# A change to a kernel

A Trainium2 kernel in raw Bass. Each change is traced through the code before it is run; then its result is given, and at the end why.

## The inputs

From the reference program:

~~~python
D_MODEL = 2048
BATCH = 1
SEQ = 256
DEPTH = 2
MIX_WIDTH = 2048
CONV_WIDTH = 1024
CONV_KERNEL = 31
MOBA_HEADS = 8
MOBA_HEAD_DIM = 128
MOBA_WIDTH = MOBA_HEADS * MOBA_HEAD_DIM
MOBA_BLOCK = 256
MOBA_TOPK = 3
MOBA_QCHUNK = 32
EVEN_IN = 3 * CONV_WIDTH + 4 * MOBA_WIDTH
DSA_HEADS = 16
DSA_HEAD_DIM = 128
DSA_WIDTH = DSA_HEADS * DSA_HEAD_DIM
Q_LORA = 512
KV_LORA = 256
IDX_HEADS = 16
IDX_DIM = 64
DSA_TOPK_MAX = 256
DSA_QCHUNK = 128
ODD_IN = Q_LORA + KV_LORA + IDX_DIM + IDX_HEADS + DSA_WIDTH
N_EVEN = (DEPTH + 1) // 2
N_ODD = DEPTH // 2
EPS = 1e-6
DEPTH_2 = 1
N_DN_HEADS = 8
DN_HEAD_DIM = 128
DN_WIDTH = N_DN_HEADS * DN_HEAD_DIM
N_FOURIER_GROUPS = 8
FOURIER_GROUP_DIM = 128
FOURIER_WIDTH = N_FOURIER_GROUPS * FOURIER_GROUP_DIM
CONV_WIDTH_2 = 5
CHUNK = 64
D_FF = 4 * D_MODEL
N_BRANCHES = 2
SPLIT_SIZES = (DN_WIDTH, DN_WIDTH, DN_WIDTH, DN_WIDTH, FOURIER_WIDTH, 4 * N_DN_HEADS, N_BRANCHES * D_MODEL)
IN_WIDTH = int(sum(SPLIT_SIZES))
def setup_inputs(seed=0):
    out = dict(first_inputs(seed))
    for name, value in second_inputs(seed + 1).items():
        if name != "x":
            out[name + "_2"] = value
    return out
def setup_inputs(seed=0):
    import zlib
    import numpy as np
    out = dict(_drawn_inputs(seed))
    spreads = {}
    factors = {'even_norm': 7.755,
     'even_b_glu': 8.0,
     'even_b_dw': 6.25,
     'even_conv_ln_g': 8.0,
     'even_conv_ln_b': 8.0,
     'even_b_pw': 7.255,
     'odd_norm': 4.294,
     'odd_q_norm': 5.846,
     'odd_kv_norm': 8.0,
     'odd_ik_ln_g': 5.805,
     'odd_ik_ln_b': 6.809,
     'g_mix_2': 4.341,
     'g_dn_head_2': 22.498,
     'g_mlp_2': 12.021,
     'g_final_2': 8.425}
    for name, (base, spread) in spreads.items():
        noise = np.random.default_rng([zlib.crc32(name.encode()), seed]).standard_normal(out[name].shape)
        drawn = base * np.exp(spread * noise) if base else spread * noise
        out[name] = jnp.asarray(drawn.astype(out[name].dtype))
    for name, factor in factors.items():
        out[name] = (out[name] * factor).astype(out[name].dtype)
    return out
~~~

## The kernel

This version passes the check below. Parts that the changes do not touch are left out, as marked.

~~~python
from contextlib import ExitStack
from itertools import count
import numpy as np
import concourse.bass as bass
from concourse import mybir
F32 = mybir.dt.float32
F32R = mybir.dt.float32r
BF16 = mybir.dt.bfloat16
ALU = mybir.AluOpType
ACT = mybir.ActivationFunctionType
AX = mybir.AxisListType
P = 128
T = 256
TT = T // P
D = 2048
DC = D // P
EPS = 1e-6
CW = 1024
TAPS = 31
HE, DH = 8, 128
# ... lines 21 to 24 left out
HN = 8
# ... lines 26 to 34 left out
    at = 0
# ... lines 36 to 87 left out
    def __init__(self, sem, names, first=0):
        self.sem = sem
# ... lines 90 to 94 left out
    def at(self, name, r=0):
        return r * self.n + (self.index[name] + 1 + self.first)
    def done(self, r):
        return r * self.n + self.first
def four1(v):
    return v.rearrange("p (n i) -> p n i", n=4)
# ... lines 101 to 129 left out
def build(nc, t, out):
    ctx = ExitStack()
    with ctx:
# ... lines 133 to 137 left out
        def steps(name, names):
            return Steps(sem(name), names)
# ... lines 140 to 153 left out
        ident = sb("ident", [P, P])
        ones = sb("ones", [P, P])
        eps = sb("eps", [P, 1])
        one = sb("one", [P, 1])
# ... lines 158 to 161 left out
        nst = sb("nst", [P, 42])
        by_row = sb("by_row", [P, T])
        dsc = sb("dsc", [P, 8, 2, TT, HN])
# ... lines 165 to 168 left out
        own = own5[:].rearrange("p a b -> p (a b)")
# ... lines 170 to 179 left out
        ps = ctx.enter_context(nc.psum_tensor("ps", [P, 4, 512], F32))
# ... lines 181 to 195 left out
        bld = sem("bld")
# ... lines 197 to 227 left out
        ln_act = steps("ln_act", ["root"] + [f"silu{c}" for c in range(8)] + [f"hi{s}" for s in range(4)])
# ... lines 229 to 233 left out
        at_act = [steps(f"at_act{w}", ["p0", "p1", "n0", "n1", "ohi"]) for w in range(2)]
        at_dve = [steps(f"at_dve{w}", ["mask", "least", "rsum", "ptc", "gate", "olo"]) for w in range(2)]
        at_mask = steps("at_mask", ["m0", "m1", "low0", "low1"])
# ... lines 237 to 241 left out
        od_dve = steps("od_dve", ["cqr", "cq0", "cq1", "bn0", "bn1", "ag0", "ag1", "r2", "iw0", "iw1", "ikr", "ikrr", "ikn0", "ikn1", "ikn2", "ikn3", "kvr",
# ... lines 243 to 247 left out
        da_act = [steps(f"da_act{w}", ["p0", "p1", "n0", "n1", "ohi"]) for w in range(2)]
        da_pe = [steps(f"da_pe{w}", ["s", "pt", "o"]) for w in range(2)]
        da_dve = [steps(f"da_dve{w}", ["mask", "least", "rsum", "ptc", "gate", "olo"]) for w in range(2)]
        mk_dve = steps("mk_dve", ["a", "b", "c", "s", "same", "neg", "nth", "which", "pick0", "pick"])
        sc_pe = steps("sc_pe", ["feat", "scal", "cum"])
        sc_act = steps("sc_act", ["whi", "ea", "b0", "b1", "e", "ln", "eg", "er"])
        sc_dve = steps("sc_dve", ["wlo", "feat", "a0", "a1", "neg", "abs", "pos", "sp", "nea", "g0", "g1", "gc", "rem", "ne"])
        fo_act = steps("fo_act", ["ab0", "ab", "odd", "hi"])
        fo_pe = steps("fo_pe", ["ab", "o"])
# ... lines 257 to 269 stand in the diff
        mx_hi = steps("mx_hi", ["hi"])
        ml_dve = rounds("ml_dve", ["sq", "hi", "lo"])
        gains = z[:, 0:8, :].rearrange("p a b -> p (a b)")
        rest, root, recip = nst[:, 10:12], nst[:, 12:14], nst[:, 14:16]
        sq_sum, sq_sum2 = nst[:, 0:8], nst[:, 16:24]
        r1, r2 = nst[:, 36:38], nst[:, 40:42]
        r_pairs = stat[:, 62:64]
        def late(r, c):
            return a[:, (c + 8) % DC] if r == 1 else a[:, c] if r in (0, 2) else b[:, c]
# ... lines 279 to 296 left out
        o_part = [(v[:, P:2 * P], v[:, 2 * P:4 * P]) for v in o_flat]
        o_turn = [v.rearrange("p a b -> p (a b)")[:, 0:3 * P] for v in o_pt]
        def four(v):
            return v.rearrange("p a (c i) -> p (a c) i", c=2)
        class Way:
            def __init__(self, w, two, both):
                self.w = w
                self.x_ps, self.y_ps = ps[:, 2 * w, :], ps[:, 2 * w + 1, :]
# ... lines 305 to 311 stand in the diff
                self.tu = both.rearrange("p (m n) -> p m n", m=8)
                self.rhs = both
                self.t, self.u = self.tu[:, 0:4, :], self.tu[:, 4:8, :]
                self.v_dec = self.t
                self.m = self.v_new = four(two[6])
                self.x = four(two[7])
                self.inv = own[:, 64 * w:64 * w + 64].rearrange("p (n i) -> p n i", n=4)
                self.prod = own[:, 128 + 64 * w:192 + 64 * w].rearrange("p (n i) -> p n i", n=4)
                self.norm = stat[:, 32 + 8 * w:40 + 8 * w]
# ... lines 321 to 324 left out
        BETA, GG, GC, EG, REM, ER, NEG, AA = range(8)
# ... lines 326 to 347 left out
        def _(sp):
# ... lines 349 to 394 left out
            for k, names in enumerate((("dt_bias_fwd_2", "dt_bias_bwd_2"), ("a_log_fwd_2", "a_log_bwd_2"))):
                for d, name in enumerate(names):
                    sp.dma_start(dtb[:, k, d * HN:(d + 1) * HN],
                                 t[name].rearrange("(a n) -> a n", a=1).broadcast_to([P, HN])).then_inc(small_in, 16)
# ... lines 399 to 495 left out
        def _(act):
            for n in range(2):
                for q in range(TT):
                    act.dma_start(x[:, q, _block(n)], t["x"][q * P:(q + 1) * P, _block(n)]).then_inc(x_in[n], 16)
                if n == 0:
                    act.dma_start(ident[:], t["c_ident"]).then_inc(ident_in, 16)
            def hi(u, slot, first=False):
# ... lines 503 to 505 left out
                nc.scalar.activation(w_hi[:, slot], raw[:, slot], ACT.Copy).then_inc(hi_done, 1)
            def his(u0, n):
                s0 = u0 % SLOTS
                assert n % SLOTS == 0
                with act.Fori(0, n // SLOTS) as i:
                    for s in range(SLOTS):
# ... lines 512 to 514 left out
                        nc.scalar.activation(w_hi[:, slot], raw[:, slot], ACT.Copy).then_inc(hi_done, 1)
# ... lines 516 to 518 left out
            def preload(n):
                if n:
                    act.wait_ge(preloaded, n)
                nc.scalar.activation(nst[:, 39:40], eps[:, 0:1], ACT.Sqrt).then_inc(preloaded, 1)
# ... lines 523 to 531 left out
            def roots_of(r, qs=range(TT)):
                act.wait_ge(nm_rs.sem, nm_rs.at("rest", r))
                for q in qs:
                    act.wait_ge(nm_sq.sem, nm_sq.at(f"s{NB - 1}{q}", r))
                    nc.scalar.activation(root[:, q:q + 1], sq_sum[:, 2 * (NB - 1) + q:2 * (NB - 1) + q + 1], ACT.Sqrt,
                                         bias=rest[:, q:q + 1], scale=1.0 / D).then_inc(nm_rt.sem, 1)
            def upper_of(r, n):
                for j in range(4):
# ... lines 540 to 542 left out
                    nc.scalar.activation(late(r, c)[:, 0, :], ps[:, 2 * (n % 2) + j // 2, (j % 2) * T:(j % 2 + 1) * T], ACT.Copy,
                                         scale=vec[:, g:g + 1]).then_inc(nm_hi.sem, 1)
# ... lines 545 to 561 left out
            act.wait_ge(bld, 3)
# ... lines 563 to 568 left out
            for n in range(NB):
# ... lines 570 to 573 left out
                nc.scalar.activation(scr[:, 0, :], x[:, 0, _block(n)], ACT.Square, accum_out=sq_sum[:, n:n + 1]).then_inc(op_act.sem, 1)
            act.wait_ge(op_dve.sem, op_dve.at("m1"))
            nc.scalar.activation(root, nst[:, 24:26], ACT.Sqrt, bias=eps[:, 0:1]).then_inc(op_act.sem, 1)
            def prime(n):
                if n:
                    act.wait_ge(primed, n)
                nc.scalar.activation(nst[:, 38:39], eps[:, 0:1], ACT.Exp).then_inc(primed, 1)
# ... lines 581 to 583 left out
            def gates(i):
                act.wait_ge(group_free, 2 * i + 2)
                act.wait_ge(tp_ev, 1)
                for y in range(2):
                    gate, row = z[:, Z_AGT + 2 * i + y, :], ROWS["even_b_glu"] + 8 + 2 * i + y
                    nc.scalar.activation(gate, gate, ACT.Sigmoid, bias=vec[:, row:row + 1]).then_inc(cv_act.sem, 1)
# ... lines 590 to 596 left out
            nc.scalar.activation(bn_root, bn_two.rearrange("p (q s) -> p s q", s=2)[:, 1, :], ACT.Sqrt, bias=eps[:, 0:1]).then_inc(ln_act.sem, 1)
            his_up(78, 80)
            act.wait_ge(ln_pe.sem, ln_pe.at("t2"))
            for c in range(8):
                part = ps[:, c // 2, (c % 2) * T:(c % 2 + 1) * T]
                g, h = ROWS["even_conv_ln_g"] + c, ROWS["even_conv_ln_b"] + c
                nc.scalar.activation(part, part, ACT.Silu, bias=vec[:, h:h + 1], scale=vec[:, g:g + 1]).then_inc(ln_act.sem, 1)
# ... lines 604 to 606 left out
            for s in range(4):
                act.wait_ge(ln_act.sem, ln_act.at(f"silu{2 * s + 1}"))
                nc.scalar.activation(b[:, 2 * s:2 * s + 2, 0, :], ps[:, s, :].rearrange("p (k n) -> p k n", k=2), ACT.Copy).then_inc(ln_act.sem, 1)
            done_to = 82
            for r, first in enumerate(E_ROUNDS):
# ... lines 612 to 619 left out
                for w in range(2):
                    act.wait_ge(at_dve[w].sem, at_dve[w].at("rsum", r))
                    for q in range(TT):
                        nc.scalar.activation(e_part[w][q], e_part[w][q], ACT.Copy,
                                             scale=stat[:, 8 * w + 6 + q:8 * w + 7 + q]).then_inc(at_act[w].sem, 1)
# ... lines 625 to 636 left out
                def pointwise(g):
                    bank = 2 * ((PW_G + g) % 2)
                    act.wait_ge(pw_dve.sem, pw_dve.at("g1", g))
                    nc.scalar.activation(a[:, 2 * g:2 * g + 2, 0, :], lin_ps[:, bank:bank + 2, 0:T], ACT.Copy).then_inc(pw_act.sem, 1)
                if r == 3:
                    pointwise(0)
                for w in range(2):
                    act.wait_ge(at_dve[w].sem, at_dve[w].at("gate", r))
                    nc.scalar.activation(b[:, 8 + 2 * r + w, 0, :], ps[:, 2 * w, 0:T], ACT.Copy).then_inc(at_act[w].sem, 1)
# ... lines 646 to 659 left out
            def roots(dst, sums, n):
                nc.scalar.activation(dst, sums, ACT.Sqrt, bias=eps[:, 0:1], scale=1.0 / n).then_inc(od_act.sem, 1)
            his_to(8, 10)
            act.wait_ge(gt_pe.sem, gt_pe.at("rows"))
            nc.scalar.activation(by_row[:], ps[:, 3, 0:T], ACT.Copy).then_inc(gt_act.sem, 1)
            act.wait_ge(unit_used, OU["cq"] + 8)
            act.wait_ge(nm_rs.sem, nm_rs.at("rn1", 1))
            for q in range(TT):
                nc.scalar.activation(z[:, 40 + 2 * q:42 + 2 * q, :].rearrange("p a n -> p (a n)"), lin_ps[:, q, :], ACT.Square,
                                     scale=recip[:, q:q + 1], accum_out=stat[:, 16 + q:17 + q]).then_inc(od_act.sem, 1)
# ... lines 670 to 678 left out
            act.wait_ge(od_dve.sem, od_dve.at("r2"))
            for q in range(TT):
                nc.scalar.activation(stat[:, 40 + q:41 + q], stat[:, 37 + 2 * q:38 + 2 * q], ACT.Sqrt, scale=stat[:, 50 + q:51 + q],
                                     bias=eps[:, 0:1]).then_inc(od_act.sem, 1)
            his_to(19, 20)
            for c in range(6):
# ... lines 685 to 688 left out
                nc.scalar.activation(b[:, (CQ + c) if c < 4 else (CKV + c - 4), 0, :], ps[:, c // 2, (c % 2) * T:(c % 2 + 1) * T], ACT.Copy,
                                     scale=vec[:, g:g + 1]).then_inc(od_act.sem, 1)
# ... lines 691 to 706 left out
            for r in range(8):
# ... lines 708 to 710 left out
                if r in (0, 1, 3):
# ... lines 712 to 715 left out
                    nc.scalar.activation(raw[:, u % SLOTS], lin_ps[:, 2 * (g % 2):2 * (g % 2) + 2, :].rearrange("p m n -> p (m n)"),
                                         ACT.Copy).then_inc(group_free, 1)
# ... lines 718 to 725 left out
                for w in range(2):
                    act.wait_ge(da_dve[w].sem, da_dve[w].at("rsum", r))
                    for q in range(TT):
                        nc.scalar.activation(o_part[w][q], o_part[w][q], ACT.Copy,
                                             scale=stat[:, 8 * w + 6 + q:8 * w + 7 + q]).then_inc(da_act[w].sem, 1)
# ... lines 731 to 734 left out
                for w in range(2):
                    h = 2 * r + w
                    act.wait_ge(da_dve[w].sem, da_dve[w].at("gate", r))
                    nc.scalar.activation(b[:, h, 0, :], ps[:, 2 * w, 0:T], ACT.Copy).then_inc(da_act[w].sem, 1)
# ... lines 739 to 760 left out
            for j in range(6, 32):
# ... lines 762 to 768 left out
                if j == 11:
                    for w in range(2):
                        act.wait_ge(da_dve[w].sem, da_dve[w].at("olo", HO // 2 - 1))
                    act.dma_start(gains, t["final_norm"].rearrange("(a n) -> a n", a=1).broadcast_to([P, D])).then_inc(gain_in, 16)
# ... lines 773 to 782 left out
            for q in range(TT):
# ... lines 784 to 792 left out
                nc.scalar.activation(root[:, q:q + 1], sq_sum2[:, 2 * (NB - 1) + q:2 * (NB - 1) + q + 1], ACT.Sqrt,
                                     bias=rest[:, q:q + 1], scale=1.0 / D).then_inc(nm_rt.sem, 1)
# ... lines 795 to 797 left out
            nc.scalar.activation(nst[:, 34:36], nst[:, 32:34], ACT.Sqrt).then_inc(mg_sq.sem, 1)
# ... lines 799 to 804 left out
            nc.scalar.activation(sc_w[:, :, 0, :], scw.rearrange("p (c n) -> p c n", c=DC), ACT.Copy).then_inc(sc_act.sem, 1)
# ... lines 806 to 811 left out
            for g in range(FG):
# ... lines 813 to 815 left out
                for q in range(TT):
                    nc.scalar.activation(z[:, 48 + q, :], ps[:, 2, q * T:(q + 1) * T], ACT.Copy, scale=r_pairs[:, q:q + 1]).then_inc(fo_act.sem, 1)
# ... lines 818 to 824 left out
                if g == 1:
                    act.wait_ge(sc_act.sem, sc_act.at("e"))
                    nc.scalar.activation(stat[:, 0:32], stat[:, 0:32], ACT.Ln, bias=one[:, 0:1]).then_inc(sc_act.sem, 1)
                unit_hi(2 * g + 5)
                act.wait_ge(fo_pe.sem, fo_pe.at("o", g))
                nc.scalar.activation(z[:, Z_DFT + 3, 0:P], ps[:, 3, P:2 * P], ACT.Copy).then_inc(fo_act.sem, 1)
                act.wait_ge(fo_dve.sem, fo_dve.at("diff", g))
                nc.scalar.activation(b[:, 8 + g, 0, :], ps[:, 3, T:2 * T], ACT.Copy).then_inc(fo_act.sem, 1)
                if g == 0:
                    act.wait_ge(sc_dve.sem, sc_dve.at("abs"))
                    nc.scalar.activation(stat[:, 0:32], stat[:, 0:32], ACT.Exp, scale=-1.0).then_inc(sc_act.sem, 1)
                if g == 5:
                    act.wait_ge(sc_dve.sem, sc_dve.at("rem"))
                    nc.scalar.activation(flat(dsc[:, EG]), flat(dsc[:, GC]), ACT.Exp).then_inc(sc_act.sem, 1)
                    nc.scalar.activation(flat(dsc[:, ER]), flat(dsc[:, REM]), ACT.Exp).then_inc(sc_act.sem, 1)
            for p in range(PAIRS):
# ... lines 841 to 844 left out
                def from_pe(w, name):
                    act.wait_ge(dn_pe[w.w].sem, dn_pe[w.w].at(name, p))
                def from_dve(w, name):
                    act.wait_ge(dn_dve[w.w].sem, dn_dve[w.w].at(name, p))
                def silus(w):
                    own = dn_act[w.w]
                    from_dve(w, f"cv1{NT - 1}")
                    nc.scalar.activation(w.feat.rearrange("p a n -> p (a n)"), w.x_ps, ACT.Silu).then_inc(own.sem, 1)
                    from_dve(w, f"cv2{NT - 1}")
                    nc.scalar.activation(w.v_feat, w.y_ps[:, 0:T], ACT.Silu).then_inc(own.sem, 1)
                def norms(w):
                    own = dn_act[w.w]
                    from_pe(w, "tr1")
# ... lines 858 to 870 stand in the diff
                def keep_m(w):
                    from_dve(w, "mm4")
                    nc.scalar.activation(w.m.rearrange("p a n -> p (a n)"), w.y_ps, ACT.Copy).then_inc(dn_act[w.w].sem, 1)
                def turned(w):
                    from_pe(w, "tr3")
                    halves_ = w.rhs.rearrange("p (a n) -> p a n", a=4)
                    nc.scalar.activation(halves_[:, 0:4:3, :], w.y_ps.rearrange("p (a n) -> p a n", a=2), ACT.Copy).then_inc(dn_act[w.w].sem, 1)
                def level(w, name):
                    from_pe(w, name)
                    nc.scalar.activation(w.x.rearrange("p a n -> p (a n)"), w.x_ps, ACT.Copy).then_inc(dn_act[w.w].sem, 1)
                def states(w):
                    from_pe(w, "s")
                    nc.scalar.activation(w.x[:, 0:2, :].rearrange("p a n -> p (a n)"), w.y_ps[:, 0:T], ACT.Copy).then_inc(dn_act[w.w].sem, 1)
                def from_state(w):
                    from_pe(w, "qs")
                    for d in range(2):
                        nc.scalar.activation(w.x[:, 2 + 1 - d, :], w.y_ps[:, d * P:(d + 1) * P], ACT.Copy,
                                             scale=dsc[:, EG, d, 1 - d, 2 * p + w.w:2 * p + w.w + 1]).then_inc(dn_act[w.w].sem, 1)
                def out_norms(w):
                    own = dn_act[w.w]
                    from_dve(w, "o")
                    for c in range(TT):
# ... lines 893 to 899 stand in the diff
                one_way, other = ways
                if p:
                    fill(3)
                else:
                    act.wait_ge(bld, 4)
                fill(4)
                silus(one_way)
                act.wait_ge(group_free, FILL_G + 4 * p - 3)
                dz = z[:, Z_DZ + 2 * p:Z_DZ + 2 * p + 2, :]
                nc.scalar.activation(dz, dz, ACT.Silu).then_inc(dz_act.sem, 1)
                fill(5, 6)
                silus(other)
                fill(7)
# ... lines 913 to 921 stand in the diff
                fill(12)
                keep_m(one_way)
                fill(13, 14)
                keep_m(other)
                for n in range(15, 21):
                    fill(n)
                    if p == PAIRS - 1 and n < 19:
                        act.wait_ge(group_free, FILL_G + 24)
                        gate = z[:, 8 * (n - 15):8 * (n - 15) + 6, :]
                        nc.scalar.activation(gate, gate, ACT.Sigmoid).then_inc(mx_act.sem, 1)
                turned(one_way)
                fill(21)
                turned(other)
# ... lines 935 to 951 left out
            def mixed(i):
                for n in range(4):
# ... lines 954 to 956 left out
                    nc.scalar.activation(w_hi[:, n], raw[:, n], ACT.Copy).then_inc(hi_done, 1)
                act.wait_ge(mx_dve.sem, mx_dve.at("sum", i))
                nc.scalar.activation(a[:, bass.ds(i * 2, 2), 0, :], lin_ps[:, bank:bank + 2, T:2 * T], ACT.Copy).then_inc(mx_hi.sem, 1)
# ... lines 960 to 966 left out
            act.dma_start(gains, t["g_final_2"].rearrange("(a n) -> a n", a=1).broadcast_to([P, D])).then_inc(gain_in, 16)
# ... lines 968 to 976 left out
                added_squares(1, 4, g0, NB - 1, (q,))
                roots_of(4, (q,))
            act.wait_ge(nm_rs.sem, nm_rs.at("rn1", 4))
            for n in range(2):
                act.wait_ge(group_free, g0 + n + 1)
                nc.scalar.activation(x[:, 1, _block(n)], x[:, 1, _block(n)], ACT.Copy, scale=recip[:, 1:2]).then_inc(fin_done[1], 1)
        @block.vector
        def _(dve):
# ... lines 985 to 991 stand in the diff
                nc.vector.tensor_copy(dst, src).then_inc(tp_ev, 1)
            def rest_of(r):
                for q in range(TT):
                    dve.wait_ge(nm_sq.sem, nm_sq.at(f"s{NB - 2}{q}", r))
                nc.vector.tensor_reduce(nst[:, 24:26], sq_sum.rearrange("p (n q) -> p q n", q=TT)[:, :, 0:NB - 1], AX.X,
                                        ALU.add).then_inc(nm_red.sem, 1)
                dve.wait_ge(nm_red.sem, nm_red.at("red", r))
                nc.vector.tensor_scalar(rest, nst[:, 24:26], 1.0 / D, EPS, ALU.mult, ALU.add).then_inc(nm_rs.sem, 1)
            def reciprocals(r, q):
                dve.wait_ge(nm_rt.sem, nm_rt.at(f"root{q}", r))
                nc.vector.reciprocal(recip[:, q:q + 1], root[:, q:q + 1]).then_inc(nm_rs.sem, 1)
# ... lines 1003 to 1013 left out
            def to_x(name, r=None, scale=None, own_scale=None):
                u0, g0 = OUTS[name]
                for n in range(NB):
# ... lines 1017 to 1019 left out
                    for q in range(TT):
                        xs, acc = x[:, q, _block(n)], lin_ps[:, 2 * ((g0 + n) % 2) + q, :]
                        by = own_scale if own_scale is not None else scale
# ... lines 1023 to 1069 left out
            nc.vector.tensor_scalar(nst[:, 24:25], stat[:, 26:27], 1.0 / D, None, ALU.mult).then_inc(own, 1)
# ... lines 1071 to 1074 left out
            dve.wait_ge(op_act.sem, op_act.at("root"))
            nc.vector.reciprocal(recip, root).then_inc(own, 1)
# ... lines 1077 to 1079 left out
            def even_out(g):
# ... lines 1081 to 1086 left out
                else:
                    both = lin_ps[:, bank:bank + 2, :].rearrange("p m (s n) -> p m s n", s=2)
                    nc.vector.tensor_tensor(both, both, by_row[:].unsqueeze(1).unsqueeze(1).broadcast_to([P, 2, 2, T]), ALU.mult).then_inc(ev_dve.sem, 1)
# ... lines 1090 to 1133 left out
            dve.wait_ge(ln_act.sem, ln_act.at("root"))
            nc.vector.reciprocal(bn_rec, bn_root).then_inc(ln_dve.sem, 1)
# ... lines 1136 to 1160 left out
            def e_sums(r, w):
                dve.wait_ge(at_act[w].sem, at_act[w].at("p1", r))
                nc.vector.reciprocal(stat[:, 8 * w + 6:8 * w + 8], stat[:, 8 * w + 4:8 * w + 6]).then_inc(at_dve[w].sem, 1)
# ... lines 1164 to 1184 left out
                dve.wait_ge(pw_act.sem, pw_act.at("hi", g))
# ... lines 1186 to 1216 left out
            def gate_out(n):
# ... lines 1218 to 1221 left out
                nc.vector.tensor_tensor(both, both, by_row[:].unsqueeze(1).unsqueeze(1).broadcast_to([P, 2, 2, T]), ALU.mult).then_inc(gt_dve.sem, 1)
# ... lines 1223 to 1247 left out
            nc.vector.reciprocal(stat[:, 44:46], stat[:, 20:22]).then_inc(own, 1)
# ... lines 1249 to 1264 left out
            nc.vector.reciprocal(stat[:, 42:44], stat[:, 40:42]).then_inc(own, 1)
# ... lines 1266 to 1274 left out
            nc.vector.reciprocal(stat[:, 46:48], stat[:, 22:24]).then_inc(own, 1)
# ... lines 1276 to 1351 left out
            def head_sums(r, w):
                dve.wait_ge(da_act[w].sem, da_act[w].at("p1", r))
                nc.vector.reciprocal(stat[:, 8 * w + 6:8 * w + 8], stat[:, 8 * w + 4:8 * w + 6]).then_inc(da_dve[w].sem, 1)
# ... lines 1355 to 1393 left out
            def rests():
# ... lines 1395 to 1399 left out
                dve.wait_ge(nm_red.sem, nm_red.at("red", 2))
                nc.vector.tensor_scalar(nst[:, 28:30], nst[:, 24:26], 1.0 / D, EPS, ALU.mult, ALU.add).then_inc(mg_rs.sem, 1)
                nc.vector.tensor_scalar(nst[:, 30:32], nst[:, 26:28], 1.0 / D, None, ALU.mult).then_inc(mg_rs.sem, 1)
            def rest_of_both(q):
                dve.wait_ge(mg_rs.sem, mg_rs.at("c2"))
                nc.vector.scalar_tensor_tensor(out=nst[:, 32 + q:33 + q], in0=sq_sum[:, 2 * (NB - 1) + q:2 * (NB - 1) + q + 1], scalar=1.0 / D,
                                               in1=nst[:, 28 + q:29 + q], op0=ALU.mult, op1=ALU.add).then_inc(mg_rs.sem, 1)
# ... lines 1407 to 1417 left out
            nc.vector.reciprocal(r1, nst[:, 34:36]).then_inc(mg_rs.sem, 1)
# ... lines 1419 to 1440 left out
            nc.vector.tensor_tensor(same, same, ident[:], ALU.add).then_inc(mk, 1)
            nc.vector.tensor_scalar(in_block, in_block, -1.0, None, ALU.mult).then_inc(mk, 1)
            nc.vector.tensor_reduce(nth, ident[:].rearrange("p (b i) -> p i b", i=BASE), AX.X, ALU.add).then_inc(mk, 1)
            four_out(2)
            nc.vector.tensor_reduce(which, ident[:].rearrange("p (b i) -> p b i", i=BASE), AX.X, ALU.add).then_inc(mk, 1)
            nc.vector.tensor_scalar(pick, ident[0:64, 0:32], 1.0, None, ALU.mult).then_inc(mk, 1)
            dve.wait_ge(mk, done("pick0"))
            nc.vector.tensor_tensor(pick, pick, ident[0:64, 32:64], ALU.add).then_inc(mk, 1)
            four_out(3)
            soft = stat[:, 0:32]
            dve.wait_ge(sc_pe.sem, sc_pe.at("feat"))
            dve.wait_ge(hs_dve.sem, hs_dve.at("rows"))
            nc.vector.tensor_tensor(sc_feat.rearrange("p (s n) -> p s n", s=2), ps[0:64, 0, :].rearrange("p (s n) -> p s n", s=2),
                                    by_row[0:64, :].unsqueeze(1).broadcast_to([64, 2, T]), ALU.mult).then_inc(sc_dve.sem, 1)
# ... lines 1455 to 1460 left out
            nc.vector.tensor_scalar(flat(dsc[:, NEG]), aa, -1.0, None, ALU.mult).then_inc(sc_dve.sem, 1)
            dve.wait_ge(sc_dve.sem, sc_dve.at("neg"))
            nc.vector.tensor_tensor(soft, flat(dsc[:, NEG]), aa, ALU.max).then_inc(sc_dve.sem, 1)
# ... lines 1464 to 1483 left out
            for g in range(FG):
# ... lines 1485 to 1487 left out
                dve.wait_ge(fo_act.sem, fo_act.at("hi", g))
# ... lines 1489 to 1491 left out
                if g == 4:
                    dve.wait_ge(sc_pe.sem, sc_pe.at("cum"))
                    nc.vector.tensor_copy(flat(dsc[:, GC]), ps[:, 0, 0:32]).then_inc(sc_dve.sem, 1)
                    nc.vector.tensor_copy(flat(dsc[:, REM]), ps[:, 0, 32:64]).then_inc(sc_dve.sem, 1)
                if g == 6:
                    dve.wait_ge(sc_act.sem, sc_act.at("er"))
                    nc.vector.tensor_scalar(flat(dsc[:, NEG]), flat(dsc[:, EG]), -1.0, None, ALU.mult).then_inc(sc_dve.sem, 1)
                if g % 2:
                    group_out(g // 2 - 4)
            two = lambda v: v.rearrange("p (c i) -> p c i", c=2).unsqueeze(1).broadcast_to([P, 2, 2, P])
            dc = lambda v: v.rearrange("p (d c) i -> p d c i", d=2)
            for p in range(PAIRS):
                def from_pe(w, name):
                    dve.wait_ge(dn_pe[w.w].sem, dn_pe[w.w].at(name, p))
                def from_act(w, name):
                    dve.wait_ge(dn_act[w.w].sem, dn_act[w.w].at(name, p))
                def after(w, name):
                    dve.wait_ge(dn_dve[w.w].sem, dn_dve[w.w].at(name, p))
                def per(n, w):
                    h = 2 * p + w.w
                    return dsc[:, n, :, :, h:h + 1].rearrange("p d c h -> p (d c) h").broadcast_to([P, 4, P])
                def col(n, d, c, w):
                    h = 2 * p + w.w
                    return dsc[:, n, d, c, h:h + 1]
                def conv(w):
# ... lines 1517 to 1520 left out
                    acc = (w.x_ps[:, 0:T], w.x_ps[:, T:2 * T], w.y_ps[:, 0:T])
                    tap = lambda k, y: vec[:, h + ROWS["conv_w_2"] + 24 * k + 8 * y:h + ROWS["conv_w_2"] + 24 * k + 8 * y + 1]
                    for y in range(3):
                        nc.vector.tensor_scalar(acc[y], src[y], tap(2, y), None, ALU.mult).then_inc(own, 1)
                    for n, (k, o0, i0, m) in enumerate(((0, 2, 0, T - 2), (1, 1, 0, T - 1), (3, 0, 1, T - 1), (4, 0, 2, T - 2))):
                        for y in range(3):
                            after(w, f"cv{y}{n}")
                            nc.vector.scalar_tensor_tensor(out=acc[y][:, o0:o0 + m], in0=src[y][:, i0:i0 + m], scalar=tap(k, y),
# ... lines 1529 to 1540 stand in the diff
                    nc.vector.tensor_tensor(y, y, per(GC, w), ALU.subtract).then_inc(own, 1)
                    after(w, "dsub")
                    nc.vector.scalar_tensor_tensor(out=y, in0=y, scalar=0.0, in1=dmask[:], op0=ALU.min, op1=ALU.add).then_inc(own, 1)
# ... lines 1544 to 1549 stand in the diff
                                                       in1=w.decay[:, n, :], op0=ALU.mult, op1=ALU.mult).then_inc(own, 1)
                    nc.vector.tensor_tensor(dc(w.qk), two(w.x_ps[:, T:2 * T]), dc(w.decay), ALU.mult).then_inc(own, 1)
                    after(w, "m3")
                    nc.vector.tensor_tensor(dc(w.x), dc(y), in_block.unsqueeze(2).broadcast_to([P, 2, 2, P]), ALU.mult).then_inc(own, 1)
                    after(w, "qk")
                    nc.vector.tensor_tensor(dc(w.mm4), dc(y), lmask[:, 4].unsqueeze(2).broadcast_to([P, 2, 2, P]), ALU.mult).then_inc(own, 1)
                    after(w, "blk")
                    sums = w.x_ps[:, 0:64].rearrange("p (n i) -> p n i", n=4)
                    nc.vector.tensor_reduce(sums, w.x.rearrange("p n (b i) -> p n i b", i=BASE), AX.X, ALU.add).then_inc(own, 1)
                    after(w, "red")
                    nc.vector.tensor_tensor(sums, sums, nth.unsqueeze(1).broadcast_to([P, 4, BASE]), ALU.add).then_inc(own, 1)
                    after(w, "dl")
                    rhs = w.rhs.rearrange("p (d c o q) -> p d c o q", d=2, c=2, o=BASE)
                    wide = [P, 2, BASE, BASE]
                    nc.vector.tensor_tensor(rhs[:, 0], sums[:, 0:2, :].unsqueeze(3).broadcast_to(wide),
                                            nth.unsqueeze(1).unsqueeze(1).broadcast_to(wide), ALU.mult).then_inc(own, 1)
                    nc.vector.tensor_tensor(rhs[:, 1], sums[:, 2:4, :].unsqueeze(2).broadcast_to(wide),
                                            nth.unsqueeze(2).unsqueeze(1).broadcast_to(wide), ALU.mult).then_inc(own, 1)
                def substitution(w):
                    own = dn_dve[w.w].sem
                    coef = w.xy_ps.rearrange("p (n o q) -> p n o q", n=4, o=BASE)
                    from_pe(w, "mby")
                    for n in range(1, BASE):
                        after(w, f"su{n - 1}" if n > 1 else "one")
                        nc.vector.tensor_tensor(w.prod[:, :, 0:n + 1], coef[:, :, n, 0:n + 1], w.inv[:, :, 0:n + 1], ALU.mult).then_inc(own, 1)
                        after(w, f"pr{n}")
                        nc.vector.tensor_reduce(w.inv[:, :, n:n + 1], w.prod[:, :, 0:n + 1], AX.X, ALU.add).then_inc(own, 1)
                    after(w, f"su{BASE - 1}")
                    part = w.x_ps[:, 0:64].rearrange("p (n i) -> p n i", n=4)
                    nc.vector.tensor_scalar(part, w.inv, 1.0, None, ALU.mult).then_inc(own, 1)
                    after(w, "cp")
                    wide = [P, 2, P // BASE, BASE]
                    for d, at in ((0, 4), (1, 2)):
                        nc.vector.tensor_tensor(w.tu[:, at:at + 2, :].rearrange("p c (b i) -> p c b i", i=BASE),
                                                part[:, 2 * d:2 * d + 2, :].unsqueeze(2).broadcast_to(wide),
                                                which.unsqueeze(2).unsqueeze(1).broadcast_to(wide), ALU.mult).then_inc(own, 1)
# ... lines 1586 to 1600 left out
                def level6(w):
                    from_pe(w, "tu6")
                    for d in range(2):
                        rows, cols = slice(64 * d, 64 * d + 64), slice(64 - 64 * d, P - 64 * d)
                        part = w.u[rows, 2 * d:2 * d + 2, cols]
                        nc.vector.tensor_tensor(part, part, four1(w.y_ps)[rows, 2 * d:2 * d + 2, cols], ALU.subtract).then_inc(dn_dve[w.w].sem, 1)
                def first_values(w):
                    own, x = dn_dve[w.w].sem, four1(w.x_ps)
                    from_pe(w, "y1")
                    for d in range(2):
                        nc.vector.tensor_scalar(w.v_dec[:, d, :], x[:, d, :], col(BETA, d, d, w), col(ER, d, d, w), ALU.mult, ALU.mult).then_inc(own, 1)
                    for d in range(2):
                        nc.vector.tensor_scalar(w.v_new[:, 2 * d + d, :], x[:, d, :], col(BETA, d, d, w), None, ALU.mult).then_inc(own, 1)
                def rests(w):
                    from_pe(w, "ks")
                    for d in range(2):
                        nc.vector.scalar_tensor_tensor(out=w.r[:, d, :], in0=four1(w.x_ps)[:, d, :], scalar=col(NEG, d, 1 - d, w),
                                                       in1=w.tok[:, 2 + 1 - d, :], op0=ALU.mult, op1=ALU.add).then_inc(dn_dve[w.w].sem, 1)
# ... lines 1619 to 1628 left out
                def normed_out(w):
                    own = dn_dve[w.w].sem
                    from_act(w, "oroot")
                    nc.vector.reciprocal(w.norm[:, 4:6], w.norm[:, 2:4]).then_inc(own, 1)
# ... lines 1633 to 1641 left out
                def lower(w):
                    from_act(w, "hi")
                    bh = b[:, 2 * p + w.w, :, :]
                    nc.vector.tensor_tensor(bh[:, 1, :], w.x_ps[:, 0:T], bh[:, 0, :].bitcast(F32), ALU.subtract).then_inc(dn_dve[w.w].sem, 1)
# ... lines 1646 to 1655 left out
                for w in ways:
                    nc.vector.tensor_reduce(w.inv, nth.unsqueeze(1).broadcast_to([P, 4, BASE]).unsqueeze(3), AX.X, ALU.add).then_inc(dn_dve[w.w].sem, 1)
# ... lines 1658 to 1698 left out
                    dve.wait_ge(mx_hi.sem, mx_hi.at("hi", r))
# ... lines 1700 to 1707 left out
            dve.wait_ge(mg_rs.sem, mg_rs.at("r1"))
            to_x("w_o_2", 3, scale=r1)
            dve.wait_ge(nm_rs.sem, nm_rs.at("rn1", 3))
            nc.vector.tensor_tensor(r2, recip, recip, ALU.mult).then_inc(sq_dve.sem, 1)
            for ph in range(4):
# ... lines 1713 to 1727 left out
                        dve.wait_ge(ml_dve.sem, ml_dve.at("hi", r))
                        nc.vector.tensor_tensor(bb[:, :, 1, :], tm2, bb[:, :, 0, :].bitcast(F32), ALU.subtract).then_inc(ml_dve.sem, 1)
                if ph == 0:
                    dve.wait_ge(sq_dve.sem, sq_dve.at("r2"))
# ... lines 1732 to 1746 left out
        def _(pe):
# ... lines 1748 to 1786 left out
            def product(u, g, parity, q, n, slot, src, k0, wait, free, ks=range(UK)):
# ... lines 1788 to 1860 left out
            nc.tensor.transpose(lin_ps[:, 2, 0:DC], pk[0:DC, 0:P], ident[0:DC, 0:DC]).then_inc(op_pe.sem, 1)
# ... lines 1862 to 1867 left out
            pe.wait_ge(bld, 3)
            of_a = lambda c: a[:, c]
            of_b = lambda c: b[:, c]
            for g in range(16):
                for q in range(4):
# ... lines 1873 to 1877 left out
                    if g == 1 and q == 3:
                        pe.wait_ge(op_dve.sem, op_dve.at("rn"))
# ... lines 1880 to 1926 left out
            def e_turned(r):
                for w in range(2):
                    pe.wait_ge(at_act[w].sem, at_act[w].at("n1", r))
# ... lines 1930 to 2081 left out
            def scores(r):
                for w in range(2):
                    h = 2 * r + w
                    qk = (h // 4) % 2
# ... lines 2086 to 2094 left out
            def probs_turned(r):
                for w in range(2):
                    pe.wait_ge(da_act[w].sem, da_act[w].at("n1", r))
# ... lines 2098 to 2161 left out
            pe.wait_ge(sc_dve.sem, sc_dve.at("feat"))
# ... lines 2163 to 2169 left out
            for g in range(FG):
# ... lines 2171 to 2186 left out
                if g == 3:
                    pe.wait_ge(sc_dve.sem, sc_dve.at("g1"))
                    for n in range(4):
                        d = n % 2
                        m = nc.tensor.matmul(ps[:, 0, 16 * n:16 * n + 16], tri[:, n, :], flat(dsc[:, GG])[:, 16 * d:16 * d + 16], start=True, stop=True)
                    m.then_inc(sc_pe.sem, 1)
            blk = lambda v, n: v[:, n * P:(n + 1) * P]
            for p in range(PAIRS):
# ... lines 2195 to 2199 left out
                def from_act(w, name):
                    pe.wait_ge(dn_act[w.w].sem, dn_act[w.w].at(name, p))
                def from_dve(w, name):
                    pe.wait_ge(dn_dve[w.w].sem, dn_dve[w.w].at(name, p))
                def to_tokens(w):
                    from_act(w, "sv")
                    for n in range(4):
                        nc.tensor.transpose(blk(w.x_ps, n), blk(w.feat[:, n // 2, :], n % 2), ident[:])
# ... lines 2208 to 2220 stand in the diff
                    for n in range(4):
                        m = nc.tensor.matmul(blk(w.y_ps, n), dsc[:, GG, n // 2, n % 2, h:h + 1].broadcast_to([P, P]), tri[:, n // 2, :],
# ... lines 2223 to 2229 stand in the diff
                                                 start=True, stop=True)
                    m.then_inc(dn_pe[w.w].sem, 1)
                def spread(w):
                    from_dve(w, "r1")
                    nc.tensor.matmul(w.x_ps, same, w.rhs[:, 0:512], start=True, stop=True).then_inc(dn_pe[w.w].sem, 1)
                    from_act(w, "mc")
                    nc.tensor.matmul(w.y_ps, same, w.rhs[:, 512:1024], start=True, stop=True).then_inc(dn_pe[w.w].sem, 1)
                def turn(w):
                    from_dve(w, "ex1")
                    for n, at in enumerate((4, 5, 2, 3)):
                        m = nc.tensor.transpose(blk(w.y_ps, n), w.tu[:, at, :], ident[:])
                    m.then_inc(dn_pe[w.w].sem, 1)
# ... lines 2242 to 2244 left out
                def level(l, ready):
                    for w in ways:
                        if l == 4:
                            from_act(w, "tt")
                        else:
                            from_dve(w, ready)
                        for n in range(4):
                            for k, o in squares(l, n):
                                m = nc.tensor.matmul(w.x_ps[o, P * n + k.start:P * n + k.stop], (w.mm4 if l == 4 else w.m)[k, n, o], w.t[k, n, k],
                                                     start=True, stop=True)
                        m.then_inc(dn_pe[w.w].sem, 1)
                    fill(1)
                    for w in ways:
                        from_act(w, f"x{l}")
                        for n in range(4):
                            if l < 6:
                                for k, o in squares(l, n):
                                    nc.tensor.matmul(w.x_ps[k, P * n + k.start:P * n + k.stop], w.u[k, n, k], w.x[k, n, k], start=True, stop=True)
                            for k, o in squares(l, n):
                                m = nc.tensor.matmul(w.y_ps[k, P * n + o.start:P * n + o.stop], w.x[o, n, k], w.u[o, n, o], start=True, stop=True)
                        m.then_inc(dn_pe[w.w].sem, 1)
                def first_solve(w):
                    from_dve(w, "u61")
                    for d in range(2):
                        m = nc.tensor.matmul(blk(w.x_ps, d), w.u[:, 3 * d, :], w.tok[:, 2 + d, :], start=True, stop=True)
                    m.then_inc(dn_pe[w.w].sem, 1)
                def states(w):
                    from_dve(w, "vd1")
                    for d in range(2):
                        m = nc.tensor.matmul(blk(w.y_ps, d), w.tok[:, d, :], w.v_dec[:, d, :], start=True, stop=True)
                    m.then_inc(dn_pe[w.w].sem, 1)
                def from_state(w):
                    from_act(w, "s")
                    from_dve(w, "v11")
                    for y, bank in ((1, w.x_ps), (0, w.y_ps)):
                        for d in range(2):
                            m = nc.tensor.matmul(blk(bank, d), blk(w.feat[:, y, :], 1 - d), w.x[:, d, :], start=True, stop=True)
                        m.then_inc(dn_pe[w.w].sem, 1)
                def second_solve(w):
                    from_dve(w, "rb")
                    for d in range(2):
                        m = nc.tensor.matmul(blk(w.x_ps, d), w.u[:, 2 * d + 1 - d, :], w.r[:, d, :], start=True, stop=True)
                    m.then_inc(dn_pe[w.w].sem, 1)
                def outputs(w):
                    from_dve(w, "v21")
                    from_act(w, "qs1")
                    for c in range(TT):
                        for d in range(2):
                            m = nc.tensor.matmul(blk(w.y_ps, c), w.qk[:, 2 * d + c, :], w.v_new[:, 2 * d + c, :], start=(d == 0), stop=(d == 1))
                    m.then_inc(dn_pe[w.w].sem, 1)
                def outputs_turned(w):
                    from_dve(w, "on")
                    for c in range(TT):
                        m = nc.tensor.transpose(blk(w.x_ps, c), w.u[:, c, :], ident[:])
                    m.then_inc(dn_pe[w.w].sem, 1)
                one_way, other = ways
                fill(7)
                to_tokens(one_way)
# ... lines 2303 to 2312 stand in the diff
                fill(9)
                spread(one_way)
                spread(other)
                fill(12)
                turn(one_way)
                turn(other)
                fill(1)
                for l, ready, n in ((4, None, 2), (5, "u4", 2), (6, "l53", 1)):
# ... lines 2321 to 2351 left out
def _tables():
# ... lines 2353 to 2366 left out
    scale = (T * P) ** -0.5
# ... lines 2368 to 2391 left out
~~~

## The check

Each version is built for the chip and then run in the instruction-level simulator with its race detector on. The run must end, and the outputs must be finite and agree with the reference within bounds. A version can fail by a data race, a semaphore race, a deadlock, NaN or inf, wrong values, a read of memory that it has not written, or a refusal by the build. The simulator fills memory that was never written with NaN and refuses most reads of bytes that still belong to an earlier tile. The race detector takes semaphore waits and drains, with what follows from them, as order. Queue order serves between TensorE's matmuls and transposes, except in the row-tile case below; on another engine it does not order a compute instruction's write after an earlier compute instruction's read, whatever the distance. It also counts as data races, when nothing orders them, two engines on one PSUM bank and 32-partition quadrant, reads included; two matmuls from different row tiles of one tiling mode into one bank and quadrant; and two Pool instructions in which different Q7 cores both read or both write the same 16 partitions, the cores being counted from each operand's start partition. A wait on an engine's compute instruction covers its earlier compute instructions. Most reads of SBUF or PSUM bytes last written under another tensor's name are refused, padding included.

## Change 1, to the kernel above

~~~diff
--- before.py
+++ after.py
@@ -257,13 +257,13 @@
         fo_dve = steps("fo_dve", ["sum", "diff", "lo"])
         dz_act = steps("dz_act", ["silu"])
         dn_dve = [steps(f"dn_dve{w}", [f"cv{y}{k}" for k in range(NT) for y in range(3)]
-                        + ["one", "rn", "qs", "ks", "dsub", "dmin", "m0", "m1", "m2", "m3", "qk", "blk", "mm4", "red", "dl", "r0", "r1"]
+                        + ["one", "ks", "rn", "dsub", "dmin", "m0", "m1", "m2", "m3", "qk", "blk", "mm4", "red", "dl", "r0", "r1"]
                         + [y for n in range(1, BASE) for y in (f"pr{n}", f"su{n}")] + ["cp", "ex0", "ex1", "t4", "u4"]
                         + [f"l5{n}" for n in range(4)] + ["u60", "u61", "vd0", "vd1", "v10", "v11", "ra", "rb", "v20", "v21",
                                                           "o", "orn", "on", "ot", "lo"]) for w in range(2)]
-        dn_act = [steps(f"dn_act{w}", ["sqk", "sv", "n0", "n1", "n2", "n3", "vt", "rootq", "root", "feat", "exp", "mc", "tt", "x4", "x5", "x6",
-                                       "s", "qs0", "qs1", "os0", "os1", "oroot", "hi"]) for w in range(2)]
-        dn_pe = [steps(f"dn_pe{w}", ["tr1", "tr2", "gc", "gram", "mbx", "mby", "tr3", "x4", "tu4", "x5", "tu5", "x6", "tu6",
+        dn_act = [steps(f"dn_act{w}", ["sqk", "sv", "n0", "n1", "n2", "n3", "root", "vt0", "vt", "r2", "be0", "be", "qe", "exp", "mc", "tt", "x4", "x5", "x6",
+                                       "s", "qs0", "qs1", "os0", "os1", "oroot0", "oroot", "hi"]) for w in range(2)]
+        dn_pe = [steps(f"dn_pe{w}", ["tr1", "gc", "gram", "mbx", "mby", "tr3", "x4", "tu4", "x5", "tu5", "x6", "tu6",
                                      "y1", "s", "ks", "qs", "y2", "o", "ot"]) for w in range(2)]
         mx_act = steps("mx_act", ["sig0", "sig1", "sig2", "sig3", "late"])
         mx_dve = steps("mx_dve", ["dng", "frg", "both", "sum"])
@@ -305,7 +305,7 @@
                 self.xy_ps = ps[:, 2 * w:2 * w + 2, :].rearrange("p a n -> p (a n)")
                 self.feat = two[0]
                 self.tok = four(two[1])
-                self.q_tok, self.v_feat = two[2][:, 0, :], two[2][:, 1, :]
+                self.v_feat = two[2][:, 1, :]
                 self.qk = four(two[2])
                 self.decay = self.mm4 = four(two[3])
                 self.r = self.decay
@@ -858,13 +858,22 @@
                     for n in range(4):
                         nc.scalar.activation(w.decay[:, n, :], w.x_ps[:, n * P:(n + 1) * P], ACT.Square,
                                              accum_out=w.norm[:, n:n + 1]).then_inc(own.sem, 1)
-                    nc.scalar.activation(w.tok[:, 2:4, :].rearrange("p a n -> p (a n)"), w.y_ps[:, 0:T], ACT.Copy).then_inc(own.sem, 1)
                     act.wait_ge(own.sem, own.at("n3", p))
-                    nc.scalar.activation(w.norm[:, 4:6], w.norm[:, 0:2], ACT.Sqrt, bias=nst[:, 8:9], scale=float(DH)).then_inc(own.sem, 1)
-                    nc.scalar.activation(w.norm[:, 6:8], w.norm[:, 2:4], ACT.Sqrt, bias=eps[:, 0:1]).then_inc(own.sem, 1)
-                def feats(w):
-                    from_pe(w, "tr2")
-                    nc.scalar.activation(w.feat.rearrange("p a n -> p (a n)"), w.x_ps, ACT.Copy).then_inc(dn_act[w.w].sem, 1)
+                    nc.scalar.activation(w.norm[:, 4:6], w.norm[:, 2:4], ACT.Sqrt, bias=eps[:, 0:1]).then_inc(own.sem, 1)
+                    act.wait_ge(own.sem, own.at("root", p))
+                    for c in range(TT):
+                        nc.scalar.activation(w.tok[:, 2 + c, :], w.y_ps[:, c * P:(c + 1) * P], ACT.Copy,
+                                             scale=w.norm[:, 4 + c:5 + c]).then_inc(own.sem, 1)
+                def betas(w):
+                    own, h = dn_act[w.w], 2 * p + w.w
+                    from_dve(w, "rn")
+                    nc.scalar.activation(w.norm[:, 6:8], w.norm[:, 6:8], ACT.Square).then_inc(own.sem, 1)
+                    act.wait_ge(own.sem, own.at("r2", p))
+                    for c in range(TT):
+                        beta = dsc[:, BETA, :, c, h]
+                        nc.scalar.activation(beta, beta, ACT.Copy, scale=w.norm[:, 6 + c:7 + c]).then_inc(own.sem, 1)
+                    act.wait_ge(own.sem, own.at("be", p))
+                    nc.scalar.activation(w.norm[:, 6:8], w.norm[:, 0:2], ACT.Identity, bias=nst[:, 9:10], scale=DH * EPS).then_inc(own.sem, 1)
                 def decays(w):
                     from_dve(w, "dmin")
                     nc.scalar.activation(w.decay.rearrange("p a n -> p (a n)"), w.y_ps, ACT.Exp).then_inc(dn_act[w.w].sem, 1)
@@ -893,7 +902,9 @@
                         nc.scalar.activation(w.v_dec[:, c, :], w.y_ps[:, c * P:(c + 1) * P], ACT.Square,
                                              accum_out=w.norm[:, c:c + 1]).then_inc(own.sem, 1)
                     act.wait_ge(own.sem, own.at("os1", p))
-                    nc.scalar.activation(w.norm[:, 2:4], w.norm[:, 0:2], ACT.Sqrt, bias=eps[:, 0:1], scale=1.0 / P).then_inc(own.sem, 1)
+                    for c in range(TT):
+                        nc.scalar.activation(w.norm[:, 2 + c:3 + c], w.norm[:, c:c + 1], ACT.Sqrt, bias=w.norm[:, 6 + c:7 + c],
+                                             scale=1.0 / P).then_inc(own.sem, 1)
                 def upper(w):
                     from_dve(w, "ot")
                     nc.scalar.activation(b[:, 2 * p + w.w, 0, :], w.x_ps[:, 0:T], ACT.Copy).then_inc(dn_act[w.w].sem, 1)
@@ -913,9 +924,9 @@
                 norms(one_way)
                 fill(8)
                 norms(other)
-                feats(one_way)
+                betas(one_way)
                 fill(9)
-                feats(other)
+                betas(other)
                 decays(one_way)
                 fill(10, 11)
                 decays(other)
@@ -985,7 +996,7 @@
             nc.vector.memset(ones[:], 1.0).then_inc(bld, 1)
             nc.vector.memset(eps[:], EPS).then_inc(bld, 1)
             nc.vector.memset(one[:], 1.0).then_inc(bld, 1)
-            nc.vector.memset(nst[:, 8:9], DH * EPS).then_inc(bld, 1)
+            nc.vector.memset(nst[:, 9:10], DH * EPS * EPS).then_inc(bld, 1)
             def vectors(k):
                 dve.wait_ge(tp_pe, k + 1)
                 dst, src = ((vec[:, DC:P], ps[:, 0, DC:P]), (vec[:, P:N_ROWS], ps[:, 1, 0:N_ROWS - P]))[k]
@@ -1529,12 +1540,10 @@
                                                            in1=acc[y][:, o0:o0 + m], op0=ALU.mult, op1=ALU.add).then_inc(own, 1)
                 def scales(w):
                     own = dn_dve[w.w].sem
+                    from_act(w, "n3")
+                    nc.vector.tensor_copy(w.tok[:, 0:2, :], four1(w.x_ps)[:, 2:4, :]).then_inc(own, 1)
                     from_act(w, "root")
-                    nc.vector.reciprocal(w.norm[:, 4:8], w.norm[:, 4:8]).then_inc(own, 1)
-                    after(w, "rn")
-                    for n, out in ((0, w.q_tok.rearrange("p (a n) -> p a n", a=2)), (2, w.tok[:, 0:2, :])):
-                        nc.vector.tensor_tensor(out, four1(w.x_ps)[:, n:n + 2, :], w.norm[:, 4 + n:6 + n].unsqueeze(2).broadcast_to([P, 2, P]),
-                                                ALU.mult).then_inc(own, 1)
+                    nc.vector.reciprocal(w.norm[:, 6:8], w.norm[:, 4:6]).then_inc(own, 1)
                 def log_decay(w):
                     own, y = dn_dve[w.w].sem, four1(w.y_ps)
                     from_pe(w, "gc")
@@ -1544,6 +1553,7 @@
                 def matrices(w):
                     own, x, y = dn_dve[w.w].sem, four1(w.x_ps), four1(w.y_ps)
                     from_act(w, "exp")
+                    from_act(w, "be")
                     from_pe(w, "gram")
                     for n in range(4):
                         nc.vector.scalar_tensor_tensor(out=y[:, n, :], in0=x[:, n % 2, :], scalar=col(BETA, n // 2, n % 2, w),
@@ -2208,13 +2218,6 @@
                     for c in range(TT):
                         m = nc.tensor.transpose(blk(w.y_ps, c), blk(w.v_feat, c), ident[:])
                     m.then_inc(dn_pe[w.w].sem, 1)
-                def to_features(w):
-                    from_dve(w, "ks")
-                    for c in range(TT):
-                        nc.tensor.transpose(blk(w.x_ps, c), blk(w.q_tok, c), ident[:])
-                    for c in range(TT):
-                        m = nc.tensor.transpose(blk(w.x_ps, 2 + c), w.tok[:, c, :], ident[:])
-                    m.then_inc(dn_pe[w.w].sem, 1)
                 def log_sums(w):
                     h = 2 * p + w.w
                     from_act(w, "vt")
@@ -2223,7 +2226,8 @@
                                              start=True, stop=True)
                     m.then_inc(dn_pe[w.w].sem, 1)
                 def grams(w):
-                    from_act(w, "feat")
+                    from_act(w, "n3")
+                    from_dve(w, "ks")
                     for y in (1, 0):
                         for c in range(TT):
                             m = nc.tensor.matmul(blk(w.x_ps, 2 * (1 - y) + c), blk(w.feat[:, 1, :], c), blk(w.feat[:, y, :], c),
@@ -2303,10 +2307,8 @@
                 fill(4)
                 to_tokens(other)
                 fill(3)
-                to_features(one_way)
                 log_sums(one_way)
                 fill(2)
-                to_features(other)
                 log_sums(other)
                 grams(one_way)
                 grams(other)
~~~

### Trace

**Step 1. The hunks in order.**
- Step tables: `dn_dve` drops "qs" and has "ks" before "rn". `dn_act` becomes n3, root, vt0, vt, r2, be0, be, qe, exp, and later oroot0, oroot. `dn_pe` loses "tr2".
- `Way`: `q_tok` (half of `two[2]`) is gone.
- ACT `norms`: one root into `norm[4:6]`, then v copied into `tok[2:4]`, scaled. `feats` gives way to `betas`, which touches `norm[6:8]` and `dsc[:, BETA]`.
- ACT `out_norms`: two Sqrt with bias `norm[6+c]`.
- Call sites: `feats` becomes `betas`.
- DVE memset: `nst[9]` in place of `nst[8]`.
- DVE `scales`: plain copy of k from `x_ps` into `tok[0:2]`, then reciprocal `norm[4:6]` to `norm[6:8]`.
- DVE `matrices`: additional wait on "be".
- PE: `to_features` removed; `grams` waits on "n3" and "ks".

**Step 2. Do the increments match the names?**
ACT for one way: `silus` gives sqk, sv. `norms` gives n0 to n3, root, vt0, vt. `betas` gives r2, be0, be, qe. `decays` gives exp. That is the table's order. `out_norms` gives os0, os1, oroot0, oroot, then `upper` gives hi. DVE `scales` increments at the copy (ks) and at the reciprocal (rn), after "one" and before dsub. PE `to_tokens` increments once, at the end of the y_ps transposes (tr1); `log_sums` gives gc and `grams` gives gram. All three tables agree with the code.

**Step 3. Is the algebra the same function?**
Let R be the diagonal of sqrt(sum k² + EPS), which is `norm[4:6]`: `norm[2:4]` holds the k sums because `feat[:, n // 2]` puts q in blocks 0 and 1 and k in blocks 2 and 3. New quantities are k = R·khat, v' = R·v and beta' = beta/R² (r2 squares the reciprocal). The matrix row is beta'_i k_i·k_j, applied through `lhsT=w.u`, thus transposed: L'B' = R(LB)R⁻¹. The solve gives R(I+LB)⁻¹v. `first_values` then multiplies by beta', leaving R⁻¹ times the old v_new. In `states`, raw k supplies the missing R, and in `qk` likewise. In `rests`, raw k times the state gives R times the old term, and `w.tok[:, 2 + 1 - d, :]` is R·v, so r is uniformly scaled by R. The second value update is left out; with BETA it follows the first.

**Step 4. Does dropping the q scale survive the head norm?**
Old q scale is 1/sqrt(DH·(s+EPS)). Old norm divides by sqrt(mean(o²)·scale² + EPS). Multiplying through gives sqrt(mean(o²) + DH·EPS·s + DH·EPS²). `qe` computes `norm[0:2] * DH*EPS + nst[9]`, with nst[9] = DH·EPS·EPS and `norm[0:2]` still the q sums. Partition is the token and c the token block, both for `norm[6+c]` and for `blk(w.y_ps, c)`. The identity is exact.

**Step 5. Is the beta slice right?**
`dsc` is [P, 8, 2, TT, HN]; `dsc[:, BETA, :, c, h]` is [P, 2], both directions of block c for head h. c = 0 and 1 cover the four elements that `col(BETA, n // 2, n % 2, w)` reads. Each head belongs to one pair and way, so p = 0 to the last pair scale each element exactly once. No second scaling occurs.

**Step 6. ACT against itself in `norms` and `betas`.**
Root reads `norm[2:4]` after `wait n3`. vt0 reads `norm[4]` after `wait root`. r2 follows `from_dve rn`. be0 and be follow `wait r2`. qe overwrites `norm[6:8]`, which be0 and be read; `act.wait_ge(own.sem, own.at("be", p))` stands between. qe's bias needs the memset: `act.wait_ge(bld, 4)` at p = 0 covers the fourth of the printed memsets. BETA's earlier sigmoid writes (b0, b1) precede "e", on which ACT itself waited.

**Step 7. Could later writes meet the reads of norm?**
os0 writes `norm[0]`, which qe read on the same engine; queue order would not do. DVE's `matrices` waited for "exp", later than qe, and `out_norms` waits for DVE "o". That chain orders it, and also orders oroot's write of `norm[2:4]` after root's read. oroot reads `norm[6+c]` after the os1 wait, which covers qe. For p+1, DVE's reciprocal writes `norm[6:8]` after `from_act root`, which covers oroot of p. Root of p+1 writes `norm[4:6]`, read by DVE in `normed_out`; `upper` waited for "ot" after it. Ordered throughout.

**Step 8. PSUM banks.**
x_ps is bank 2w, y_ps bank 2w+1. ACT n0 to n3 read x_ps; DVE's copy waits `from_act(w, "n3")`, so the two readers never share the bank. Then ACT reads y_ps for vt while DVE reads x_ps: different banks. `log_sums` writes y_ps after "vt", covering vt0. `grams` writes x_ps after n3 and ks. DVE next writes y_ps after gram, exp. No collision.

**Step 9. SBUF operands of `grams`, and what the removed transposes ordered.**
`feat` is the silu output, written by sqk, and n3 lies after sqk. It holds features by tokens, the shape the transposed-back data had, and no printed instruction overwrites it before `from_state`. `tok[0:2]` is read in `states` after "vd1", past ks. `v_feat` lies under `qk`; DVE writes qk after "gram", which covers tr1. The Square scratch in `decay` is overwritten by exp after ACT's n3 wait. Losing tr2 exposes nothing.

**Step 10. BETA between engines.**
ACT writes, DVE reads. `matrices` waits on both "exp" and "be" for its way. Since ACT runs betas(other) before decays(one), even the other head's write is finished when matrices(one) starts.

**Step 11. Could the new wait cycle?**
betas(other) waits for rn(other), which needs root(other), which needs tr1(other), and PE issues that before both `log_sums`. The old feats(other) sat in the same place and needed ks(other), rn(other) and a later PE block. The DVE call order is left out, but every new dependency is a subset of the old. PE fill totals are unchanged.

**Step 12. Operand legality and nst[9].**
The DVE copy has one PSUM input and an SBUF output. ACT takes [P,1] scale and bias, and Identity sits in every table set. Columns 0:8 and 10:12 of `nst` are named; whether left-out lines use column 8 or 9 cannot be seen. No printed line does.

**Step 13. Weighing.**
No printed line yields a fault. The riskiest new access is qe's overwrite of `norm[6:8]` with its later read in oroot, closed by the "be" wait and the os1 wait. Residual risk lies in left-out users of the renamed steps or of nst[9]. The forecast is that the version runs and agrees with the reference.

Verdict before the run: it passes the check (chance of passing: 88 in 100).

### Result

The version passed the check. It also gave the right result on a Trainium2 chip.

## Why change 1 passed

A near version failed with a data race:

~~~text
PsumBankConflict: PSUM bank conflict (core 0): DVE READ(ps) and the earlier Activation READ(ps) both use PSUM bank 4, partitions 0-31, and nothing orders them: the earlier instruction is Activation instruction #621 and engine DVE is only synchronized with Activation instructions through #611.
Prior Instruction I-3182 : ACT Activation out=[dt.float32@z_set+12160:[[14336, 128], [1, 128]], dt.float32@stat_set+35:[[64, 128], [1, 1]]] in=[dt.float32@ps_set+384:[[2048, 128], [1, 128]], 0, 1, 0] func=ActivationFunctionType.Square  update:S[dn_act0]++1
[cut]
~~~

From that version to this one:

~~~diff
--- before.py
+++ after.py
@@ -1541,5 +1541,5 @@
                 def scales(w):
                     own = dn_dve[w.w].sem
-                    from_pe(w, "tr1")
+                    from_act(w, "n3")
                     nc.vector.tensor_copy(w.tok[:, 0:2, :], four1(w.x_ps)[:, 2:4, :]).then_inc(own, 1)
                     from_act(w, "root")
~~~

The easiest place to break was the new copy in `scales`. It reads `four1(w.x_ps)[:, 2:4, :]`, the same x_ps bank that ACT's four Square instructions n0 to n3 read. What keeps it right is `from_act(w, "n3")` before `nc.vector.tensor_copy(w.tok[:, 0:2, :], ...)`: DVE starts on the bank only after the last Square.

The near version had `from_pe(w, "tr1")` there. tr1 also releases ACT's Squares, so both engines could read the bank together. Its message shows that: `DVE READ(ps) and the earlier Activation READ(ps) both use PSUM bank 4`. The earlier one is Activation instruction #621, a Square with input ps+384 and accumulator output at stat+35, which is block 3 into `w.norm[:, 3:4]`, hence n3 of way 0. DVE was synchronized only through #611.

The rule, two engines on one PSUM bank and quadrant with reads included, is in the message, the check and the PSUM page of the Trainium skill.

The arithmetic holds too. R cancels between v, BETA and raw k, and `qe` puts DH·EPS·s + DH·EPS² in the head norm's bias, which makes up for the dropped q scale.

The trace in hindsight. The forecast was right. Step 8 decided it: it names `from_act(w, "n3")` as the line that keeps the two readers of x_ps apart, which is what the near version's message confirms. Steps 3 and 4 give the algebra, and the result agrees with them.

One false statement, in step 8: "DVE next writes y_ps after gram, exp". `log_decay` writes y_ps earlier, at `nc.vector.tensor_tensor(y, y, per(GC, w), ALU.subtract)`, after `from_pe(w, "gc")`. It is safe because `log_sums` comes after ACT's "vt".

Steps 11 and 12 rested partly on left-out lines: the DVE call order, and other users of `nst` columns 8 and 9. The pass settles those doubts for this version.

To carry over. When a copy out of PSUM stops depending on another engine's result and its wait is relaxed, check that it still waits for that engine's last read of the same bank; the producer's semaphore alone releases both readers at once.
